# A change to a kernel

A Trainium2 kernel in raw Bass. Each change is traced through the code before it is run; then its result is given, and at the end why.

## The inputs

From the reference program:

~~~python
D_MODEL = 1024
BATCH = 1
SEQ = 512
DEPTH = 1
SB_HEADS = 8
SB_HEAD_DIM = 64
SB_WIDTH = SB_HEADS * SB_HEAD_DIM
SB_BLOCK = 128
GDN_HEADS = 4
GDN_HEAD_DIM = 128
GDN_WIDTH = GDN_HEADS * GDN_HEAD_DIM
GDN_CHUNK = 64
CONV_K = 4
EPS = 1e-6
SPLIT_SIZES = (3 * SB_WIDTH, SB_WIDTH, 3 * GDN_WIDTH, GDN_WIDTH, GDN_HEADS, GDN_HEADS, D_MODEL, D_MODEL)
N_IN = 3 * SB_WIDTH + SB_WIDTH + 3 * GDN_WIDTH + GDN_WIDTH + 2 * GDN_HEADS + 2 * D_MODEL
DIFF_HEADS = 4
DIFF_HEAD_DIM = 64
DIFF_WIDTH = DIFF_HEADS * 2 * DIFF_HEAD_DIM
FOX_HEADS = 8
FOX_HEAD_DIM = 64
FOX_WIDTH = FOX_HEADS * FOX_HEAD_DIM
MIX_WIDTH = DIFF_WIDTH + FOX_WIDTH
IN_COLS = 3 * DIFF_WIDTH + 3 * FOX_WIDTH + FOX_HEADS
D_FF = 4 * D_MODEL
N_BUCKETS = 32
MAX_DISTANCE = 128
Q_BLOCK = 128
NEG = -1e30
_drawn_inputs = setup_inputs
def setup_inputs(seed=0):
    out = dict(first_inputs(seed))
    for name, value in second_inputs(seed + 1).items():
        if name != "x":
            out[name + "_2"] = value
    return out
def setup_inputs(seed=0):
    import zlib
    import numpy as np
    out = dict(_drawn_inputs(seed))
    spreads = {}
    factors = {'b_f_2': 39.216, 'lam_q1_2': 26.158, 'lam_k1_2': 2.782, 'lam_q2_2': 8.0, 'lam_k2_2': 8.0}
    for name, (base, spread) in spreads.items():
        noise = np.random.default_rng([zlib.crc32(name.encode()), seed]).standard_normal(out[name].shape)
        drawn = base * np.exp(spread * noise) if base else spread * noise
        out[name] = __import__('jax').numpy.asarray(drawn.astype(out[name].dtype))
    for name, factor in factors.items():
        out[name] = (out[name] * factor).astype(out[name].dtype)
    return out
~~~

## The kernel

This version passes the check below. Parts that the changes do not touch are left out, as marked.

~~~python
import numpy as np
import concourse.bass as bass
from concourse import mybir
F32 = mybir.dt.float32
F32R = mybir.dt.float32r
BF16 = mybir.dt.bfloat16
ALU = mybir.AluOpType
ACT = mybir.ActivationFunctionType
AXX = mybir.AxisListType.X
P = 128
T, D = 512, 1024
NT, KT = T // P, D // P
# ... lines 13 to 24 left out
SLABS_A = 0
SLABS_MERGE = 32
SLABS_BRANCH = 48
SLABS_OUT = 56
SLABS_B = 64
# ... lines 30 to 62 left out
class Memory:
    def __init__(self, nc):
# ... lines 65 to 112 left out
        self.banks = [nc.alloc_psum_tensor(f"bank{b}", [P, T], F32).ap() for b in range(8)]
# ... lines 114 to 143 left out
        self.q_sq = take("q_sq", [P, T])
# ... lines 145 to 178 left out
class Signals:
    def __init__(self, nc):
# ... lines 181 to 200 left out
        self.q_sq, self.k_norm, self.k_gate = one("q_sq"), one("k_norm"), one("k_gate")
# ... lines 202 to 204 left out
        self.state_ps, self.state, self.w_set = one("state_ps"), one("state"), one("w_set")
        self.o_sum, self.o_dve, self.o_act, self.ogd_lo = one("o_sum"), one("o_dve"), one("o_act"), one("ogd_lo")
# ... lines 207 to 233 left out
def sync_program(nc, t, out, m, s):
# ... lines 235 to 255 left out
    for n in range(32):
# ... lines 257 to 267 left out
        tall(SLABS_A + n, w1, w1, A_COLS[c] + i * P, 4)
# ... lines 269 to 330 left out
            f = slice(512 * half, 512 * half + 512)
            sp.wait_ge(s.row_added, 2 * (8 + j) + half + 1)
            sp.dma_start(out[0, j * P:(j + 1) * P, f], m.x1[:, j, f]).then_inc(s.out, 16)
    sp.wait_ge(s.out, 16 * 2 * NT)
def tensor_program(nc, m, s):
    pe = nc.tensor
    banks, mat = m.banks, m.mat
    ident = mat["ident"]
    class Tall:
        def __init__(self, slab, tiles, bank_free, done=0):
            self.slab, self.tiles, self.bank_free, self.at = slab, tiles, bank_free, 24 * done
        def to(self, end):
            while self.at < end:
                tile, term = divmod(self.at, 24)
                k, part = divmod(term, 3)
                n, bank = self.slab + tile, banks[tile % 2]
                if term == 0:
                    pe.wait_ge(s.slab_lo[n % 4], n // 4 + 1)
                    self.bank_free(tile)
                a, b = PARTS[part]
                p = pe.matmul(bank, m.slab_k8(n % 4)[:, a, k, :], m.hT[:, b, k, :], start=term == 0, stop=term == 23)
                if term == 23:
                    p.then_inc(s.slab_done[n % 4], 1)
                self.at += 1
        def rest(self):
            self.to(24 * self.tiles)
    def norm_transposes(scr, r, half):
        pe.wait_ge(s.n_scaled, 4 * r + 2 * half + 2)
        if half:
            pe.wait_ge(s.hT_lo, 16 * r + 8)
        for k in range(KT):
            o = banks[NORM_BANKS[r][half][k // 2]][:, HALF * (k % 2):HALF * (k % 2) + HALF]
            for j in range(2):
                p = pe.transpose(chunk(o, j), scr[:, 2 * half + j, k * P:(k + 1) * P], ident)
            if k % 2:
                p.then_inc(s.n_T, 1)
    def half_tiles(r, slab, half, tiles=(0, 1, 2, 3)):
        f = slice(HALF * half, HALF * half + HALF)
        for tile in tiles:
            n, bank = slab + tile, banks[tile_bank(r, tile)]
            if half == 0:
                pe.wait_ge(s.slab_lo[n % 4], n // 4 + 1)
            for k in range(KT):
                if tile == 0:
                    pe.wait_ge(s.hT_lo, 16 * r + 8 * half + max(k + 1, 2))
                for part, (a, b) in enumerate(PARTS):
                    p = pe.matmul(bank[:, f], m.slab_k8(n % 4)[:, a, k, :], m.hT[:, b, k, f], start=k == 0 and part == 0, stop=k == 7 and part == 2)
            if half == 1:
                p.then_inc(s.slab_done[n % 4], 1)
    def narrow(w, acc):
        for k in range(KT):
            for b in range(2):
                p = pe.matmul(acc[0:64, :], w[:, k, :], m.hT[:, b, k, :], start=k == 0 and b == 0, stop=k == KT - 1 and b == 1)
        return p
    def narrow_rows(sums, acc):
        for j in range(NT):
            p = pe.matmul(acc[:, j * 8:(j + 1) * 8], sums[:, j * P:(j + 1) * P], mat["eye32"][0:64, 0:8], start=True, stop=True)
        return p
    pe.wait_ge(s.w_zero, 2)
    zeros = m.wab_s.rearrange("p k n -> p (k n)")
    for _ in range(14):
        pe.matmul(banks[3], zeros[:, 0:P], zeros, start=True, stop=True)
    pe.wait_ge(s.rows_in, 16 * 6)
    pe.transpose(banks[2][:, 0:73], m.stage[0:73, :], ident[0:73, 0:73]).then_inc(s.cols_T, 1)
    pe.wait_ge(s.cols, 1)
    norm_transposes(m.scr, 0, 0)
    half_tiles(0, SLABS_A, 0, (0, 1))
    norm_transposes(m.scr, 0, 1)
    half_tiles(0, SLABS_A, 0, (2, 3))
    half_tiles(0, SLABS_A, 1)
    def tile_a_free(first):
        def wait(tile):
            if (first + tile) // 2:
                pe.wait_ge(s.tile_a[tile % 2], (first + tile) // 2)
        return wait
    tiles = Tall(SLABS_A, 8, tile_a_free(0), 4)
    pe.wait_ge(s.small_dve, 1)
    narrow(m.wab_s, banks[5]).then_inc(s.small_pe, 1)
    pe.wait_ge(s.small_in, 16 * 10)
    pe.matmul(banks[4][0:4, 0:384], m.rel, m.hot, start=True, stop=True).then_inc(s.cols_T, 1)
# ... lines 411 to 417 stand in the diff
        p = pe.matmul(gb[:, n, 0:16].rearrange("p (h c) -> p h c", h=4), mat[name], m.gates[:, :, 0, :], start=True, stop=True)
    p.then_inc(s.small_pe, 1)
    tiles.rest()
    qT, kT, bv, bk, kd, qg, intra, MT, Ca, Cb, X, XT, PP, misc, tmp, gate = m.gbuf
    S = misc[:, 0:P]
    Cs, CX = (Ca, Cb), (tmp, PP)
    def delta_decay(i):
        if i:
            pe.wait_ge(s.o_dve, 4 * (i - 1) + 1)
        else:
            pe.wait_ge(s.small_act, 10)
        pe.wait_ge(s.decay_in, 2 * i + 1)
        pe.matmul(banks[7], mat["ones"], Ca, start=True, stop=True).then_inc(s.delta_ps, 1)
# ... lines 431 to 437 stand in the diff
            p = pe.transpose(chunk(banks[6], c), chunk(kT, c), ident)
        p.then_inc(s.delta_ps, 1)
    def delta_v_rows(i):
        pe.wait_ge(s.v_dve, 2 * i + 2)
        pe.wait_ge(s.decay_exp, 3 * i + 1)
        for c in range(4):
            p = pe.transpose(chunk(banks[7], c), chunk(PP, c), ident)
        p.then_inc(s.delta_ps, 1)
    def delta_gram(i):
        if i:
            pe.wait_ge(s.o_act, 4 * (i - 1) + 2)
        else:
            pe.wait_ge(s.small_act, 7)
        for c in range(4):
            p = pe.matmul(chunk(banks[5], c), chunk(kT, c), chunk(kT, c), start=True, stop=True)
        p.then_inc(s.delta_ps, 1)
        pe.wait_ge(s.q_dve, 2 * i + 2)
        pe.wait_ge(s.bk_kd, 2 * (i + 1))
        for c in range(4):
            p = pe.matmul(chunk(banks[6], c), chunk(kT, c), chunk(qT, c), start=True, stop=True)
        p.then_inc(s.delta_ps, 1)
    def delta_gram_T(i):
        pe.wait_ge(s.gram_set, 2 * i + 1)
        for c in range(4):
            p = pe.transpose(chunk(banks[5], c), chunk(X, c), ident)
        p.then_inc(s.delta_ps, 1)
    def delta_level_first(i, l):
        C, w = Cs[l % 2], 1 << l
        pe.wait_ge(s.lev_c, 3 * i + l - 3)
        pe.wait_ge(s.inv, 7 * i + 2 * (l - 3))
        for c in range(4):
            o = banks[5][:, c * 64:(c + 1) * 64].rearrange("p (b w) -> p b w", w=w)
            p = pe.matmul(o, chunk(C, c), by_level(chunk(X, c), l)[:, :, 0, :], start=True, stop=True)
        p.then_inc(s.lev_ps, 1)
    def delta_level_second(i, l):
        Y, w = CX[l % 2], 1 << l
        pe.wait_ge(s.lev_y, 3 * i + l - 3)
        pe.wait_ge(s.lev_zero, 3 * i + l - 3)
        if l == LEVELS[0]:
            pe.wait_ge(s.k_gate, 3 * i + 3)
            pe.wait_ge(s.gram_set, 2 * i + 2)
        for c in range(4):
            o = banks[6][:, c * 64:(c + 1) * 64].rearrange("p (b w) -> p b w", w=w)
            p = pe.matmul(o, chunk(Y, c), by_level(chunk(XT, c), l)[:, :, 1, :], start=True, stop=True)
        if l < LEVELS[-1]:
            for c in range(4):
                o = banks[7][:, c * 64:(c + 1) * 64].rearrange("p (b w) -> p b w", w=w)
                p = pe.matmul(o, chunk(XT, c), by_level(chunk(Y, c), l)[:, :, 0, :], start=True, stop=True)
        p.then_inc(s.lev_ps, 1)
    def delta_solve(i):
        pe.wait_ge(s.inv, 7 * (i + 1))
        for c in range(4):
            p = pe.matmul(chunk(banks[5], c), chunk(XT, c), chunk(bv, c), start=True, stop=True)
        p.then_inc(s.state_ps, 1)
        for c in range(4):
            p = pe.matmul(chunk(banks[7], c), chunk(bk, c), chunk(XT, c), start=True, stop=True)
        p.then_inc(s.state_ps, 1)
    def delta_from_state(i, c):
        pe.wait_ge(s.state, 7 * i + 2 * c)
        pe.wait_ge(s.w_set, i + 1)
        pe.matmul(banks[5][:, 0:P], chunk(Cb, c), S, start=True, stop=True).then_inc(s.state_ps, 1)
        pe.wait_ge(s.qg, i + 1)
        pe.matmul(chunk(banks[7], c), S, chunk(qg, c), start=True, stop=False)
    def delta_chunk(i, c):
        pe.wait_ge(s.state, 7 * i + 2 * c + 1)
        pe.wait_ge(s.w_set, i + 1)
        p = pe.matmul(chunk(banks[7], c), chunk(Ca, c), chunk(intra, c), start=c == 0, stop=True)
        if c < 3:
            pe.matmul(banks[6][:, 0:P], chunk(kd, c), chunk(Ca, c), start=True, stop=True).then_inc(s.state_ps, 1)
        else:
            p.then_inc(s.state_ps, 1)
    def delta_o_sum(i):
        pe.wait_ge(s.o_dve, 4 * i + 2)
        pe.matmul(banks[5], mat["ones"], tmp, start=True, stop=True).then_inc(s.o_sum, 1)
    qc, kc, vn, La, Lb, pa, pb, Csa, Csb, sgate = m.sbuf
    def stick_v_rows(i):
        if i:
            pe.wait_ge(s.osb_dve, 2 * i)
        else:
            pe.wait_ge(s.cols, 2)
# ... lines 518 to 548 left out
    for i in range(3):
        tiles = Tall(SLABS_A + 8 * (i + 1), 8, tile_a_free(8 * (i + 1)))
# ... lines 551 to 622 left out
    tiles = Tall(SLABS_MERGE, 16, merge_free)
# ... lines 624 to 697 left out
        for bank, src, k0 in ((ba, m.osb, 0), (bb, m.ogd, 4)):
# ... lines 699 to 711 left out
    def half_by_tokens(slab, src, half_banks, scr, r):
        for pair in range(2):
            for q in range(4):
                n = slab + q
# ... lines 716 to 729 left out
    def next_halves(slab, scr, r):
        half_tiles(r, slab, 0)
        norm_transposes(scr, r, 1)
        half_tiles(r, slab, 1)
# ... lines 734 to 747 left out
    tiles = Tall(SLABS_B, 6, tile_b_free(0), 4)
# ... lines 749 to 859 left out
        tiles = Tall(SLABS_B + 6 * (i + 1), 6, tile_b_free(6 * (i + 1)))
# ... lines 861 to 925 left out
        def to(self, end):
            while self.at < end:
                next(self.steps)
                self.at += 1
    i = 3
    tiles = HeadsOut()
# ... lines 932 to 1029 left out
def scalar_program(nc, t, m, s):
    act = nc.scalar
    banks = m.banks
    def split(n):
        q = n % 4
        act.wait_ge(s.filled[q], 32 * (n // 4 + 1))
        if n >= 4:
            act.wait_ge(s.slab_done[q], n // 4)
        act.copy(m.ring[:, q, 0, :], m.raw_ring[:, q, :]).then_inc(s.slab_hi[q], 1)
    def norm_squares(r, j, src, scr, col):
        act.activation(scr[:, j, :], src[:, j, :], ACT.Square, accum_out=m.stat[:, col + j:col + j + 1]).then_inc(s.n_sq, 1)
# ... lines 1041 to 1068 left out
    split(SLABS_A)
# ... lines 1070 to 1074 left out
    split(SLABS_A + 1)
# ... lines 1076 to 1078 left out
    split(SLABS_A + 2)
    act.wait_ge(s.n_rstd, 8)
    act.activation(m.scr[:, 3, :], m.x1[:, 3, :], ACT.Copy, scale=m.stat[:, 3:4]).then_inc(s.n_scaled, 1)
    split(SLABS_A + 3)
    norm_high(0, 1, m.prew_col)
    def tile_a(g, early=False):
        n, b = g % 8, g % 2
        slab = SLABS_A + g
        if g > 1 and not early:
            split(slab + 2)
        act.wait_ge(s.slab_done[slab % 4], slab // 4 + 1)
# ... lines 1090 to 1100 left out
                act.wait_ge(s.g_dve, 2 * i)
        dst = m.raw_tiles[n][:, ::-1] if n in (4, 5) else m.raw_tiles[n]
        act.copy(dst, banks[tile_bank(0, g)]).then_inc(s.tile_a[b], 1)
    qT, kT, bv, bk, kd, qg, intra, MT, Ca, Cb, X, XT, PP, misc, tmp, gate = m.gbuf
    CX = (tmp, PP)
    def q_tile(i):
        return MT if i else tmp
    def v_tile(i):
        return bv if i else X
    def delta_q_log(i):
        if i:
            act.wait_ge(s.lev_c, 3 * i)
        act.wait_ge(s.conv, 12 * i + 4)
        log_of_sigmoid(q_tile(i), qT, s.q_sig, 4 * i)
    def delta_k_log(i):
        if i:
            act.wait_ge(s.state_ps, 9 * i - 7)
        act.wait_ge(s.conv, 12 * i + 8)
        log_of_sigmoid(XT, kT, s.k_sig, 4 * i)
    def delta_v_log(i):
        act.wait_ge(s.conv, 12 * i + 12)
        log_of_sigmoid(v_tile(i), PP, s.v_sig, 4 * i)
    def delta_q_square(i):
        if i:
            act.wait_ge(s.o_dve, 4 * (i - 1) + 2)
        act.wait_ge(s.q_dve, 2 * i + 2)
        act.activation(m.q_sq, qT, ACT.Square, scale=P * EPS ** 0.5).then_inc(s.q_sq, 1)
    def delta_k_norm(i):
        ks = m.k_stat
        act.wait_ge(s.delta_ps, 6 * i + 1)
        for c in range(4):
            p = act.activation(chunk(XT, c), chunk(banks[6], c), ACT.Square, accum_out=ks[:, 0, c:c + 1])
        p.then_inc(s.k_norm, 1)
        act.wait_ge(s.k_norm, 4 * i + 1)
        act.activation(ks[:, 0, :], ks[:, 0, :], ACT.Ln, bias=m.eps_c).then_inc(s.k_norm, 1)
        act.wait_ge(s.k_norm, 4 * i + 2)
        act.activation(ks[:, 1, :], ks[:, 0, :], ACT.Exp, scale=-0.5).then_inc(s.k_norm, 1)
        act.activation(ks[:, 2, :], ks[:, 0, :], ACT.Exp, scale=-1.0).then_inc(s.k_norm, 1)
    tile_a(0)
    act.wait_ge(s.wab_in, 16)
    act.wait_ge(s.w_zero, 2)
    act.copy(m.wab_s[:, :, 0:8], m.wab.rearrange("p (k n) -> p k n", k=8)).then_inc(s.small_act, 1)
    tile_a(2)
    tile_a(1)
    delta_q_log(0)
    delta_k_log(0)
    delta_v_log(0)
    act.wait_ge(s.small_dve, 8)
    act.activation(m.stat[:, 62:64], m.stat[:, 60:62], ACT.Exp).then_inc(s.small_act, 1)
    tile_a(3)
    act.wait_ge(s.small_dve, 13)
    act.activation(m.sp_e, m.sp_z, ACT.Abs).then_inc(s.small_act, 1)
    exponential(tmp, s.q_dve, 1, s.q_sig)
    act.wait_ge(s.small_act, 3)
    act.activation(m.sp_e, m.sp_e, ACT.Exp, scale=-1.0).then_inc(s.small_act, 1)
    act.wait_ge(s.small_act, 4)
    act.activation(m.sp_e, m.sp_e, ACT.Ln, bias=m.one_c).then_inc(s.small_act, 1)
    act.activation(m.ea, m.alog, ACT.Exp).then_inc(s.small_act, 1)
    exponential(XT, s.k_dve, 1, s.k_sig)
    act.activation(m.be, m.ab[:, :, 4:8], ACT.Exp, scale=-1.0).then_inc(s.small_act, 1)
    exponential(X, s.v_dve, 1, s.v_sig)
    split(SLABS_A + 6)
    split(SLABS_A + 7)
    act.wait_ge(s.small_pe, 3)
    gb = banks[7].rearrange("p (a n) -> p a n", a=8)
    act.copy(m.gcum, gb[:, 0, 0:16].rearrange("p (h c) -> p h c", h=4))
    for n in range(3):
        act.activation(m.gates[:, :, 2 + n, :], gb[:, n, 0:16].rearrange("p (h c) -> p h c", h=4), ACT.Exp).then_inc(s.small_act, 1)
    def delta_decay(i):
        act.wait_ge(s.decay_diff, 2 * i + 2)
        act.activation(misc, banks[7], ACT.Exp).then_inc(s.decay_exp, 1)
        act.activation(Cb, Cb, ACT.Exp, scale=-1.0).then_inc(s.decay_exp, 1)
        act.activation(Ca, Ca, ACT.Exp).then_inc(s.decay_exp, 1)
    def delta_mT(i):
        act.wait_ge(s.delta_ps, 6 * (i + 1))
        act.copy(MT, banks[5]).then_inc(s.mT_set, 1)
    def delta_level(i, l):
        w = 1 << l
        act.wait_ge(s.lev_ps, 6 * i + 2 * (l - 3) - 1)
        act.copy(by_level(CX[l % 2], l)[:, :, 0, :], banks[5][:, 0:T // 2].rearrange("p (cb w) -> p cb w", w=w)).then_inc(s.lev_y, 1)
# ... lines 1181 to 1189 stand in the diff
        act.activation(tmp, tmp, ACT.Exp, scale=-0.5).then_inc(s.o_act, 1)
    def delta_out_high(i):
        act.wait_ge(s.o_dve, 4 * i + 4)
        act.copy(m.ogd[:, 0, i, :], X).then_inc(s.o_act, 1)
    qc, kc, vn, La, Lb, pa, pb, Csa, Csb, sgate = m.sbuf
    def stick_v(i):
        act.wait_ge(s.sb_T, i + 1)
        act.copy(vn, banks[4]).then_inc(s.sb_v, 1)
    def stick_soft(i, t_):
        w = (t_ + 1) * P
        for h in range(2):
            act.wait_ge(s.sb_z[h], 4 * i + t_ + 1)
            log_of_sigmoid((pa, pb)[h][:, 0:w], banks[2 + h][:, 0:w], s.sb_act[h], 16 * i + 4 * t_)
    def stick_exp(i, t_):
        w = (t_ + 1) * P
        for h in range(2):
            act.wait_ge(s.sb_x[h], 4 * i + t_ + 1)
            act.activation((pa, pb)[h][:, 0:w], (La, Lb)[h][:, 0:w], ACT.Exp).then_inc(s.sb_act[h], 1)
    def stick_weights(i, t_):
        w = (t_ + 1) * P
        for h in range(2):
            act.wait_ge(s.sb_wT[h], 4 * i + t_ + 1)
            act.copy((Csa, Csb)[h][:, 0:w], banks[2 + h][:, 0:w]).then_inc(s.sb_w[h], 1)
    def stick_gate(i):
        log_of_sigmoid(sgate, m.rawsb[:, 3, :], s.sbg_sig, 4 * i)
        exponential(sgate, s.sbg_dve, 2 * i + 1, s.sbg_sig)
    def stick_out(i):
        act.wait_ge(s.osb_dve, 2 * i + 1)
        act.copy(m.osb[:, 0, i, :], La).then_inc(s.osb_hi, 1)
    for g in range(4, 8):
        tile_a(g, early=g < 6)
    for i in range(3):
        g = 8 * (i + 1)
        delta_k_norm(i)
        stick_soft(i, 0)
        tile_a(g)
        stick_exp(i, 0)
        stick_v(i)
        stick_weights(i, 0)
        delta_decay(i)
        delta_q_square(i)
        stick_soft(i, 1)
        stick_exp(i, 1)
        delta_mT(i)
        tile_a(g + 1)
        stick_weights(i, 1)
        tile_a(g + 2)
        log_of_sigmoid(gate, m.rawg, s.g_sig, 4 * i)
        stick_soft(i, 2)
        exponential(gate, s.g_dve, 2 * i + 1, s.g_sig)
        delta_level(i, 4)
        tile_a(g + 3)
        stick_exp(i, 2)
        stick_gate(i)
        delta_level(i, 5)
        stick_weights(i, 2)
        stick_soft(i, 3)
        delta_level(i, 6)
        delta_q_log(i + 1)
        tile_a(g + 4)
        stick_exp(i, 3)
        exponential(MT, s.q_dve, 2 * i + 3, s.q_sig)
        delta_w(i)
        delta_k_log(i + 1)
        delta_v_log(i + 1)
        stick_weights(i, 3)
        tile_a(g + 5)
# ... lines 1257 to 1264 stand in the diff
    def merge_tile(n):
        slab = SLABS_MERGE + n
        split(slab + 2)
        if n:
            exponential(merge_dst(n - 1), s.mg_min, n, s.mg_sig)
        act.wait_ge(s.slab_done[slab % 4], slab // 4 + 1)
        if n == 4:
            act.wait_ge(s.steps, 120)
        if n == 8:
            act.wait_ge(s.conv, 48)
            act.wait_ge(s.sb_qk, 8)
            act.wait_ge(s.sb_T, 4)
            act.wait_ge(s.sbg_dve, 8)
            act.wait_ge(s.g_dve, 8)
        log_of_sigmoid(merge_dst(n), banks[n % 2], s.mg_sig, 4 * n)
    def merge_dst(n):
        return m.sig_sb[:, n, :] if n < 8 else m.sig_gd[:, n - 8, :]
    i = 3
    delta_k_norm(i)
    merge_tile(0)
    delta_decay(i)
    delta_q_square(i)
    log_of_sigmoid(gate, m.rawg, s.g_sig, 4 * i)
    merge_tile(1)
    merge_tile(2)
    delta_mT(i)
    merge_tile(3)
    stick_soft(i, 0)
    exponential(gate, s.g_dve, 2 * i + 1, s.g_sig)
    stick_v(i)
    stick_exp(i, 0)
    merge_tile(4)
    stick_weights(i, 0)
    delta_level(i, 4)
    stick_soft(i, 1)
    stick_gate(i)
    stick_exp(i, 1)
    delta_level(i, 5)
    stick_weights(i, 1)
    merge_tile(5)
    stick_soft(i, 2)
    delta_level(i, 6)
    merge_tile(6)
    stick_exp(i, 2)
    delta_w(i)
    stick_weights(i, 2)
    stick_soft(i, 3)
    merge_tile(7)
    stick_exp(i, 3)
    merge_tile(8)
    delta_out(i)
    stick_weights(i, 3)
    delta_out_high(i)
    stick_out(i)
    for n in range(9, 16):
        merge_tile(n)
    exponential(merge_dst(15), s.mg_min, 16, s.mg_sig)
    for c in range(8):
        split(SLABS_BRANCH + c + 2)
        act.wait_ge(s.branch, 4 * c + 3)
        act.copy(m.merged[:, 0, c, :], m.mtmp[:, c % 2, 0, :]).then_inc(s.br_hi, 1)
    def row_squares(r, j, half, bank, scr):
        f = slice(512 * half, 512 * half + 512)
        act.activation(scr[:, j, f], banks[bank], ACT.Square, accum_out=m.stat[:, 8 + 3 * j + half:9 + 3 * j + half]).then_inc(s.r_sq[half], 1)
    def norm_scale(r, j, scr):
        act.wait_ge(s.n_rstd, 2 * (4 * r + j + 1))
        act.activation(scr[:, j, :], m.x1[:, j, :], ACT.Copy, scale=m.stat[:, 4 + j:5 + j]).then_inc(s.n_scaled, 1)
    def residual(r, slab, lo_banks, hi_banks, scr, split_next, weight):
        act.wait_ge(s.slab_done[(slab - 1) % 4], (slab - 1) // 4 + 1)
        for j in range(NT):
            row_squares(r, j, 0, lo_banks[j], scr)
        for j in range(2):
            act.wait_ge(s.half_done, 3 * r + j + 1)
            row_squares(r, j, 1, hi_banks[j], scr)
        act.wait_ge(s.row_added, 8 * r + 2)
        norm_squares(r + 1, 0, m.x1, scr, 4)
        split(split_next)
        act.wait_ge(s.row_added, 8 * r + 4)
        norm_squares(r + 1, 1, m.x1, scr, 4)
        norm_scale(r + 1, 0, scr)
# ... lines 1345 to 1350 left out
        act.wait_ge(s.slab_done[(slab + 3) % 4], (slab + 3) // 4 + 1)
# ... lines 1352 to 1361 left out
    def tile_b(g):
        n, b, i = g % 6, g % 2, g // 6
        slab = SLABS_B + g
        if g > 1:
            split(slab + 2)
        act.wait_ge(s.slab_done[slab % 4], slab // 4 + 1)
# ... lines 1368 to 1423 left out
    def diff_square(i, n, r):
        t_ = DIFF_T[n][r]
        act.wait_ge(s.d_o[n], 2 * i + r + 1)
        act.activation(diff_rows[2 * n][:, 0:P], chunk(od, t_), ACT.Square, accum_out=m.stat[:, 24 + t_:25 + t_]).then_inc(s.d_act[n], 1)
# ... lines 1428 to 1574 left out
def vector_program(nc, t, m, s):
    dve = nc.vector
    banks, mat = m.banks, m.mat
# ... lines 1578 to 1602 left out
    qT, kT, bv, bk, kd, qg, intra, MT, Ca, Cb, X, XT, PP, misc, tmp, gate = m.gbuf
    S = misc[:, 0:P]
    CX = (tmp, PP)
    def delta_conv(i, n, dst):
        at = 12 * i + 4 * n
        if i:
            dve.wait_ge((s.delta_ps, s.delta_ps, s.lev_ps)[n], (6 * i - 1, 6 * i - 1, 6 * i - 2)[n])
            if n == 0:
                dve.wait_ge(s.q_sq, i)
        dve.wait_ge(s.tile_a[n % 2], 4 * i + n // 2 + 1)
        dve.tensor_scalar(dst, m.cin[:, n, 0:T], m.conv_col[:, n, 0, i:i + 1], None, ALU.mult).then_inc(s.conv, 1)
        for j in range(1, 4):
            dve.wait_ge(s.conv, at + j)
            dve.scalar_tensor_tensor(dst, m.cin[:, n, j:j + T], m.conv_col[:, n, j, i:i + 1], dst, ALU.mult, ALU.add).then_inc(s.conv, 1)
# ... lines 1617 to 1635 left out
    least(tmp, qT, s.q_sig, 3, s.q_dve)
    dve.wait_ge(s.small_dve, 6)
    dve.tensor_scalar(m.late, mat["after"], NEG, None, ALU.mult)
    dve.tensor_reduce(stat[:, 60:61], lq1, AXX, ALU.add).then_inc(s.small_dve, 1)
    dve.tensor_reduce(stat[:, 61:62], lq2, AXX, ALU.add).then_inc(s.small_dve, 1)
# ... lines 1641 to 1647 left out
    least(X, PP, s.v_sig, 3, s.v_dve)
    dve.wait_ge(s.small_dve, 10)
    dve.tensor_scalar(m.lam_c, m.lam_c, LAM_INIT, None, ALU.add).then_inc(s.small_dve, 1)
# ... lines 1651 to 1653 left out
    dve.tensor_tensor(m.sp_z, m.ab[:, :, 0:4], m.dtb.unsqueeze(1).broadcast_to([P, 4, 4]), ALU.add).then_inc(s.small_dve, 1)
    least(XT, kT, s.k_sig, 3, s.k_dve)
    times(qT, qT, tmp, s.q_sig, 4, s.q_dve)
    times(kT, kT, XT, s.k_sig, 4, s.k_dve)
    times(PP, PP, X, s.v_sig, 4, s.v_dve)
    dve.tensor_scalar(m.front, mat["after"], NEG, -NEG, ALU.mult, ALU.add)
    dve.wait_ge(s.small_act, 7)
    dve.scalar_tensor_tensor(m.sp_z, m.sp_z, 0.0, m.sp_e, ALU.max, ALU.add).then_inc(s.small_dve, 1)
    dve.tensor_scalar(m.be, m.be, 1.0, None, ALU.add).then_inc(s.small_dve, 1)
# ... lines 1663 to 1677 left out
            p.then_inc(s.decay_diff, 1)
    def delta_keys(i):
        ks = m.k_stat
        if i == 0:
            dve.wait_ge(s.small_dve, 18)
        dve.wait_ge(s.k_norm, 4 * (i + 1))
        dve.tensor_tensor(ks[:, 4:6, :], m.gates[:, i, 1:3, :], ks[:, 2:3, :].broadcast_to([P, 2, 4]), ALU.mult).then_inc(s.k_gate, 1)
        dve.tensor_tensor(ks[:, 3, :], m.gates[:, i, 1, :], ks[:, 1, :], ALU.mult).then_inc(s.k_gate, 1)
        dve.tensor_tensor(v4(kd), v4(banks[6]), along(m.gates[:, i, 3, :]), ALU.mult).then_inc(s.bk_kd, 1)
        dve.wait_ge(s.k_gate, 3 * i + 1)
        dve.tensor_tensor(v4(bk), v4(banks[6]), along(ks[:, 5, :]), ALU.mult).then_inc(s.bk_kd, 1)
    def delta_values(i):
        dve.wait_ge(s.delta_ps, 6 * i + 3)
        dve.wait_ge(s.k_gate, 3 * i + 2)
        dve.tensor_tensor(v4(bv), v4(banks[7]), along(m.k_stat[:, 3, :]), ALU.mult).then_inc(s.k_gate, 1)
    def delta_gram(i):
        dve.wait_ge(s.delta_ps, 6 * i + 4)
        dve.wait_ge(s.decay_in, 2 * i + 2)
        for b in range(4):
            r = slice(32 * b, 32 * b + 32)
            dve.tensor_tensor(v4(m.diag)[r], v4(banks[5])[r, :, r], v4(Cb)[r, :, r], ALU.mult).then_inc(s.diag, 1)
        dve.tensor_tensor(X, banks[5], Cb, ALU.mult).then_inc(s.gram_set, 1)
        dve.wait_ge(s.diag, 7 * i + 4)
        dve.transpose(m.multipliers[:, 0:BLOCK - 1, :].rearrange("p k (cs c) -> p k cs c", c=BLOCK),
                      m.diag.rearrange("p (cs k) -> p k cs", k=BLOCK)[:, 0:BLOCK - 1, :].unsqueeze(3)
                      .broadcast_to([P, BLOCK - 1, 8, BLOCK])).then_inc(s.diag, 1)
        dve.wait_ge(s.decay_exp, 3 * i + 3)
        dve.wait_ge(s.delta_ps, 6 * i + 5)
        dve.tensor_tensor(intra, banks[6], Ca, ALU.mult).then_inc(s.gram_set, 1)
        dve.wait_ge(s.gram_set, 2 * i + 2)
        dve.tensor_copy(m.diag_invT, mat["eye32"]).then_inc(s.diag, 1)
    def delta_substitute(i, first, last):
        rows, product = (x.rearrange("p (cs c) -> p cs c", c=BLOCK) for x in (m.diag_invT, m.multipliers[:, BLOCK - 1, :]))
        if first == 0:
            dve.wait_ge(s.diag, 7 * i + 5)
            dve.wait_ge(s.diag, 7 * i + 6)
        for k in range(first, last):
            at = 30 * i + 2 * k
            factor = m.multipliers[:, k, :].rearrange("p (cs c) -> p cs c", c=BLOCK)[:, :, k + 1:]
            if k:
                dve.wait_ge(s.steps, at)
            dve.tensor_tensor(product[:, :, k + 1:], factor, rows[:, :, k:k + 1].broadcast_to([P, 8, BLOCK - 1 - k]), ALU.mult).then_inc(s.steps, 1)
            dve.wait_ge(s.steps, at + 1)
            dve.tensor_tensor(rows[:, :, k + 1:], rows[:, :, k + 1:], product[:, :, k + 1:], ALU.subtract).then_inc(s.steps, 1)
    def delta_blocks(i):
        def whole(x):
            return x.rearrange("p (c b x) -> p c b x", c=4, b=4)
        def in_blocks(x):
            return v4(x).unsqueeze(2).broadcast_to([P, 4, 4, 32])
        block32 = mat["block32"].rearrange("p (b x) -> p b x", b=4).unsqueeze(1).broadcast_to([P, 4, 4, 32])
        dve.wait_ge(s.steps, 30 * (i + 1))
        dve.transpose(m.diag_inv, m.diag_invT).then_inc(s.diag, 1)
        dve.tensor_tensor(whole(XT), in_blocks(m.diag_invT), block32, ALU.mult).then_inc(s.inv, 1)
        dve.wait_ge(s.diag, 7 * i + 7)
        dve.wait_ge(s.delta_ps, 6 * (i + 1))
        dve.tensor_tensor(whole(X), in_blocks(m.diag_inv), block32, ALU.mult).then_inc(s.inv, 1)
    def delta_zero(i, l):
        dve.memset(by_level(CX[l % 2], l)[:, :, 1, :], 0.0).then_inc(s.lev_zero, 1)
    def delta_level(i, l):
        w = 1 << l
        dve.wait_ge(s.lev_ps, 6 * i + 2 * (l - 3))
        half = by_level(XT, l)[:, :, 1, :]
        dve.tensor_tensor(half, half, banks[6][:, 0:T // 2].rearrange("p (cb w) -> p cb w", w=w), ALU.subtract).then_inc(s.inv, 1)
        if l < LEVELS[-1]:
            half = by_level(X, l)[:, :, 0, :]
            dve.tensor_tensor(half, half, banks[7][:, 0:T // 2].rearrange("p (cb w) -> p cb w", w=w), ALU.subtract).then_inc(s.inv, 1)
    def delta_u(i):
        dve.wait_ge(s.state_ps, 9 * i + 1)
        dve.tensor_copy(Ca, banks[5]).then_inc(s.state, 1)
    def delta_state(i, c):
        dve.wait_ge(s.state_ps, 9 * i + 2 * c + 3)
        if c == 0:
            dve.wait_ge(s.qg, i + 1)
            dve.tensor_copy(S, banks[6][:, 0:P]).then_inc(s.state, 1)
        else:
            dve.scalar_tensor_tensor(S, S, m.gates[:, i, 4, c:c + 1], banks[6][:, 0:P], ALU.mult, ALU.add).then_inc(s.state, 1)
        dve.wait_ge(s.state_ps, 9 * i + 2 * c + 4)
        dve.tensor_tensor(chunk(Ca, c + 1), chunk(Ca, c + 1), banks[5][:, 0:P], ALU.subtract).then_inc(s.state, 1)
    def delta_out(i):
        dve.wait_ge(s.state_ps, 9 * i + 9)
# ... lines 1758 to 1764 stand in the diff
        dve.tensor_tensor(X, X, gate, ALU.mult).then_inc(s.o_dve, 1)
    def delta_out_low(i):
        dve.wait_ge(s.o_act, 4 * i + 4)
        dve.tensor_tensor(m.ogd[:, 1, i, :], X, m.ogd[:, 0, i, :].bitcast(F32), ALU.subtract).then_inc(s.ogd_lo, 1)
    qc, kc, vn, La, Lb, pa, pb, Csa, Csb, sgate = m.sbuf
    def stick_qk(i):
        if i:
            dve.wait_ge(s.osb_dve, 2 * i - 1)
        dve.wait_ge(s.tile_a[1], 4 * i + 2)
        dve.wait_ge(s.tile_a[0], 4 * i + 3)
        dve.tensor_scalar(qc, m.rawsb[:, 0, :], 64 ** -0.5, None, ALU.mult).then_inc(s.sb_qk, 1)
        dve.tensor_copy(kc, m.rawsb[:, 1, :]).then_inc(s.sb_qk, 1)
    def stick_soft(i, t_):
        w = (t_ + 1) * P
        at = 4 * i + t_
        for h in range(2):
            dve.wait_ge(s.sb_act[h], 4 * at + 1)
            dve.tensor_scalar((La, Lb)[h][:, 0:w], banks[2 + h][:, 0:w], 0.0, None, ALU.max).then_inc(s.sb_l[h], 1)
        for h in range(2):
            if at:
                dve.wait_ge(s.sb_av[h], at)
            dve.wait_ge(s.sb_act[h], 4 * at + 3)
            dve.wait_ge(s.sb_l[h], 2 * at + 1)
            dve.tensor_tensor_scan((Csa, Csb)[h][:, 0:w], (La, Lb)[h][:, 0:w], (pa, pb)[h][:, 0:w], 0.0, ALU.add, ALU.add).then_inc(s.sb_l[h], 1)
        for h in range(2):
            dve.wait_ge(s.sb_l[h], 2 * at + 2)
            dve.tensor_tensor((La, Lb)[h][:, 0:w], banks[2 + h][:, 0:w], (Csa, Csb)[h][:, 0:w], ALU.subtract).then_inc(s.sb_x[h], 1)
    def stick_gate(i):
        least(sgate, m.rawsb[:, 3, :], s.sbg_sig, 4 * i + 3, s.sbg_dve)
        times(sgate, m.rawsb[:, 3, :], sgate, s.sbg_sig, 4 * i + 4, s.sbg_dve)
    def stick_out(i):
        dve.wait_ge(s.sb_av[0], 4 * (i + 1))
        dve.wait_ge(s.sb_av[1], 4 * (i + 1))
        dve.wait_ge(s.sbg_dve, 2 * i + 2)
        dve.tensor_tensor(La, sgate, banks[4], ALU.mult).then_inc(s.osb_dve, 1)
    def stick_out_low(i):
        dve.wait_ge(s.osb_hi, i + 1)
        dve.tensor_tensor(m.osb[:, 1, i, :], La, m.osb[:, 0, i, :].bitcast(F32), ALU.subtract).then_inc(s.osb_dve, 1)
    for i in range(3):
        if i == 0:
            stick_qk(i)
        delta_keys(i)
        stick_soft(i, 0)
        delta_decay(i)
        delta_values(i)
        stick_soft(i, 1)
        delta_gram(i)
        delta_zero(i, 4)
        delta_substitute(i, 0, 15)
        delta_blocks(i)
        least(gate, m.rawg, s.g_sig, 4 * i + 3, s.g_dve)
        stick_soft(i, 2)
        delta_level(i, 4)
        times(qg, qT, misc, s.decay_exp, 3 * i + 1, s.qg)
        delta_zero(i, 5)
        delta_zero(i, 6)
        times(gate, m.rawg, gate, s.g_sig, 4 * i + 4, s.g_dve)
        stick_gate(i)
        delta_conv(i + 1, 0, qT)
        delta_level(i, 5)
        delta_conv(i + 1, 1, kT)
        stick_soft(i, 3)
        delta_level(i, 6)
        least(MT, qT, s.q_sig, 4 * i + 7, s.q_dve)
        delta_u(i)
        delta_conv(i + 1, 2, PP)
        delta_state(i, 0)
        least(XT, kT, s.k_sig, 4 * i + 7, s.k_dve)
        delta_state(i, 1)
        least(bv, PP, s.v_sig, 4 * i + 7, s.v_dve)
        times(qT, qT, MT, s.q_sig, 4 * i + 8, s.q_dve)
        delta_state(i, 2)
        stick_out(i)
        delta_out(i)
        times(kT, kT, XT, s.k_sig, 4 * i + 8, s.k_dve)
        if i < 2:
            stick_qk(i + 1)
        stick_out_low(i)
        delta_out_low(i)
        times(PP, PP, bv, s.v_sig, 4 * i + 8, s.v_dve)
# ... lines 1845 to 1882 left out
    delta_out(i)
# ... lines 1884 to 1890 left out
    for c in range(8):
# ... lines 1892 to 1900 left out
        dve.tensor_tensor(tmp2[:, 0, :], tmp2[:, 0, :], tmp2[:, 1, :], ALU.add).then_inc(s.branch, 1)
        dve.wait_ge(s.br_hi, c + 1)
        dve.tensor_tensor(m.merged[:, 1, c, :], tmp2[:, 0, :], m.merged[:, 0, c, :].bitcast(F32), ALU.subtract).then_inc(s.branch, 1)
    def row_sum(r, j):
# ... lines 1905 to 1907 left out
        dve.tensor_tensor(st[:, 2:3], st[:, 0:1], st[:, 1:2], ALU.add).then_inc(s.row_sum, 1)
# ... lines 1909 to 1911 left out
    def row_add(r, j, lo_bank, hi_bank):
# ... lines 1913 to 1915 left out
        for half, bank in enumerate((lo_bank, hi_bank)):
            f = slice(512 * half, 512 * half + 512)
            dve.scalar_tensor_tensor(m.x1[:, j, f], banks[bank], st[:, 2:3], m.x1[:, j, f], ALU.mult, ALU.add).then_inc(s.row_added, 1)
# ... lines 1919 to 1937 left out
    for h in range(4):
        dve.tensor_tensor(m.bias_w[:, h, 384:512], m.bias_w[:, h, 384:512], mat["causal"], ALU.add).then_inc(s.small_dve, 1)
# ... lines 1940 to 1946 left out
    dve.tensor_tensor(fz, banks[6][:, 0:32].rearrange("p (t h) -> p t h", t=4), m.bfb.unsqueeze(1).broadcast_to([P, 4, 8]), ALU.add).then_inc(s.small_dve, 1)
# ... lines 1948 to 1959 left out
    def diff_max(i, n, r, part, bank):
# ... lines 1961 to 1968 left out
        dve.tensor_tensor_reduce(out=diff_rows[2 * n + part][:, 0:w], in0=banks[bank][:, 0:w], in1=m.bias_w[:, i, T - w:T], scale=1.0,
                                 scalar=-3.0e38, op0=ALU.add, op1=ALU.max, accum_out=mx).then_inc(s.d_max[n], 1)
        dve.wait_ge(s.d_max[n], at + 1)
        dve.tensor_scalar(mx, mx, -1.0, None, ALU.mult).then_inc(s.d_max[n], 1)
    def diff_weights(i, n, r):
# ... lines 1974 to 1986 left out
        dve.scalar_tensor_tensor(a, b, st[:, 5:6], a, ALU.mult, ALU.add).then_inc(sem, 1)
# ... lines 1988 to 1997 left out
    def fox_max(i, h, t_):
# ... lines 1999 to 2004 left out
        dve.tensor_tensor_reduce(out=fox_rows[h][:, 0:w], in0=banks[6 + h][:, 0:w], in1=m.cum[:, 2 * (i % 2) + h, 0:w], scale=1.0,
                                 scalar=-3.0e38, op0=ALU.add, op1=ALU.max, accum_out=mx).then_inc(s.f_dve[h], 1)
# ... lines 2007 to 2130 left out
def gpsimd_program(nc, m, s):
    pool = nc.gpsimd
    mat, stat = m.mat, m.stat
    def split(n):
        q = n % 4
        pool.wait_ge(s.slab_hi[q], n // 4 + 1)
        pool.tensor_tensor(m.ring[:, q, 1, :], m.raw_ring[:, q, :], m.ring[:, q, 0, :].bitcast(F32), ALU.subtract).then_inc(s.slab_lo[q], 1)
    def rstd(dst, n, ready, value, done, before):
        w = dst.shape[1]
        pool.wait_ge(ready, value)
        pool.tensor_scalar(dst, dst, 1.0 / n, EPS, ALU.mult, ALU.add).then_inc(done, 1)
# ... lines 2142 to 2150 left out
    def residual(r, slab):
# ... lines 2152 to 2155 left out
        split(slab)
        split(slab + 1)
        split(slab + 2)
        row_rstd(r, 2)
        row_rstd(r, 3)
        split(slab + 3)
# ... lines 2162 to 2174 left out
    def delta_gates(i):
        if i:
            pool.wait_ge(s.state_ps, 9 * i)
# ... lines 2178 to 2192 left out
    for i in range(3):
        n = SLABS_A + 8 * (i + 1) + 2
# ... lines 2195 to 2238 left out
    for j in range(NT):
        st = stat[:, 8 + 3 * j:11 + 3 * j]
        pool.wait_ge(s.r_sq[0], 8 + j + 1)
        pool.tensor_scalar(st[:, 2:3], st[:, 0:1], 1.0 / D, EPS, ALU.mult, ALU.add).then_inc(s.row_sum, 1)
# ... lines 2243 to 2270 left out
~~~

## The check

Each version is built for the chip and then run in the instruction-level simulator with its race detector on. The run must end, and the outputs must be finite and agree with the reference within bounds. A version can fail by a data race, a semaphore race, a deadlock, NaN or inf, wrong values, a read of memory that it has not written, or a refusal by the build. The simulator fills memory that was never written with NaN and refuses most reads of bytes that still belong to an earlier tile.

## Change 1, to the kernel above

~~~diff
--- before.py
+++ after.py
@@ -411,7 +411,7 @@
     tiles.to(112)
     pe.wait_ge(s.small_dve, 9)
     narrow_rows(m.ab_sums, banks[6]).then_inc(s.small_pe, 1)
-    tiles.to(133)
+    tiles.to(142)
     pe.wait_ge(s.small_dve, 17)
     gb = banks[7].rearrange("p (a n) -> p a n", a=8)
     for n, name in enumerate(("upper", "after", "ones")):
@@ -431,7 +431,7 @@
     def delta_k_rows(i):
         pe.wait_ge(s.k_dve, 2 * i + 2)
         if i:
-            pe.wait_ge(s.state, 7 * i - 1)
+            pe.wait_ge(s.o_dve, 4 * (i - 1) + 2)
         else:
             pe.wait_ge(s.small_dve, 12)
         for c in range(4):
@@ -1181,9 +1181,12 @@
     def delta_w(i):
         act.wait_ge(s.state_ps, 9 * i + 2)
         act.copy(Cb, banks[7]).then_inc(s.w_set, 1)
-    def delta_out(i):
+    def delta_out(i, slab=None):
         act.wait_ge(s.o_dve, 4 * i + 1)
-        act.activation(tmp, X, ACT.Square).then_inc(s.o_act, 1)
+        act.wait_ge(s.state, 7 * i + 6)
+        act.activation(banks[6], X, ACT.Square).then_inc(s.o_act, 1)
+        if slab is not None:
+            split(slab)
         act.wait_ge(s.o_sum, i + 1)
         act.activation(tmp, banks[5], ACT.Ln, bias=m.eps_q, scale=1.0 / P).then_inc(s.o_act, 1)
         act.wait_ge(s.o_act, 4 * i + 2)
@@ -1257,8 +1260,7 @@
         exponential(XT, s.k_dve, 2 * i + 3, s.k_sig)
         exponential(bv, s.v_dve, 2 * i + 3, s.v_sig)
         stick_out(i)
-        split(SLABS_A + g + 8)
-        delta_out(i)
+        delta_out(i, SLABS_A + g + 8)
         tile_a(g + 6, early=True)
         delta_out_high(i)
         tile_a(g + 7)
@@ -1758,7 +1760,7 @@
         dve.tensor_copy(X, banks[7]).then_inc(s.o_dve, 1)
         dve.wait_ge(s.o_act, 4 * i + 1)
         dve.wait_ge(s.q_sq, i + 1)
-        dve.tensor_tensor(tmp, tmp, m.q_sq, ALU.add).then_inc(s.o_dve, 1)
+        dve.tensor_tensor(tmp, banks[6], m.q_sq, ALU.add).then_inc(s.o_dve, 1)
         dve.wait_ge(s.o_act, 4 * i + 3)
         dve.scalar_tensor_tensor(X, X, m.gnw_col, tmp, ALU.mult, ALU.mult).then_inc(s.o_dve, 1)
         dve.wait_ge(s.o_dve, 4 * i + 3)
~~~

### Trace

1. The hunks, in order.
 - `tiles.to(133)` becomes `tiles.to(142)` in `tensor_program`. It touches first-group slabs, `banks[tile % 2]` and the place of the gate matmuls into `banks[7]`.
 - `delta_k_rows` for i > 0 waits `s.o_dve, 4 * (i - 1) + 2` in place of `s.state, 7 * i - 1`. It guards `banks[6]`.
 - Scalar `delta_out` gains a `slab` argument and a wait `s.state, 7 * i + 6`. The square goes to `banks[6]` instead of `tmp`, and a `split` may follow it.
 - The loop's `split(SLABS_A + g + 8)` moves from before `delta_out` to inside it.
 - Vector `delta_out` adds `banks[6]` and `m.q_sq` into `tmp`.

2. Tile advance. `Tall(SLABS_A, 8, tile_a_free(0), 4)` starts at `at = 96`, tile 4. The value 112 lies in tile 4. Tile 5 covers terms 120 to 143. Both 133 and 142 stop inside tile 5, so its term-0 waits (`slab_lo` and `tile_a[1]` >= 2) are met on the way in either version. Nine more matmuls are issued with no new wait. Term 143, which increments `slab_done`, stays in `tiles.rest()`. The gate matmuls target `banks[7]` and these target `banks[1]`. Nothing changes beyond timing.

3. Who else holds `banks[6]` when the square is written? In group i the last printed users are `delta_chunk` c = 0, 1, 2, each writing `banks[6][:, 0:P]`, and the reads in vector `delta_state`. Counting `s.state`:
 - `delta_u` gives 7i+1.
 - c = 0 gives 7i+2 (S copy) and 7i+3.
 - c = 1 gives 7i+4 and 7i+5.
 - c = 2 gives 7i+6 (the S update, which reads `banks[6]`) and 7i+7.
 So the wait for 7i+6 is exactly the completion of the last `banks[6]` read: 6 for i = 0, 13 for i = 1, 27 for i = 3. That read itself waited on `state_ps` 9i+7, so the write by TensorE is ordered too. At c = 3, `delta_chunk` does not touch the bank.

4. Is the new read ordered? Vector has `dve.wait_ge(s.o_act, 4 * i + 1)` before the add. The o_act count per group is Square (+1), Ln (+2), Exp (+3), high copy (+4). The Square still carries the first increment, so the add waits for its completion. For i = 0 the value is 1; for i = 2 it is 9. The split placed after the square increments `slab_hi`, not `o_act`, so the count holds.

5. Legality. ScalarE may write 4-byte elements to PSUM, and `banks` are F32. The Trainium skill's PSUM page allows a VectorE instruction at most one tensor input from PSUM: `banks[6]` is the only one, because `m.q_sq` comes from `take` beside the SBUF buffers and was already paired with `tmp`. The shape [P, T] in F32 is 512 columns, 2 KiB, one bank. The square fills the whole bank, so the add reads no column left over from `banks[6][:, 0:P]`.

6. `tmp` is now first written by Vector instead of Scalar. Could an earlier accessor of `tmp` still be running? `tmp` is `CX[0]`, used at levels 4 and 6. Scalar writes it in `delta_level`, TensorE waits `lev_y` and reads it in `delta_level_second`, and that increments `lev_ps`. Vector's `delta_level(i, 6)` waits `lev_ps` 6i+6, so both the Scalar write and the TensorE reads precede the new write. In the previous group, Scalar's Exp into `tmp` was awaited through `o_act` 4(i-1)+3. In group 0 `tmp` also held the query sigmoid, whose Scalar work is awaited by `times(qT, qT, tmp, s.q_sig, 4, s.q_dve)`.

7. After the add, `delta_o_sum` waits `o_dve` 4i+2 before reading `tmp`, and Scalar's Ln waits `o_sum` i+1 before overwriting it. These links are unchanged. Scalar's Square reads X after `o_dve` 4i+1, and Vector rewrites X only after `o_act` 4i+3.

8. Next writer of `banks[6]`: `delta_k_rows(i)` transposes. It waits `o_dve` 4(i-1)+2, the completion of the add that reads the bank: 2, 6, 10 for i = 1, 2, 3. What did the removed `state` wait cover? It was 7(i-1)+6, the S update. The add waited on `o_act` 4(i-1)+1, and that Square waited on the same state value, so the old edge survives through two semaphores. `delta_gram`'s second part and the level matmuls into the bank come after `delta_k_rows` in the solve sequence and have their own waits.

9. Does the new TensorE wait risk a cycle? `delta_k_rows(i)` already waits `k_dve` 2i+2. In Vector's loop that increment belongs to `times(kT, kT, XT, ...)`, which stands after `delta_out(i - 1)`. Vector reaches it only after the waits on `o_act` 4(i-1)+3, and hence on `o_sum`. The new value is therefore older than one already required, and no new cycle can arise.

10. The moved split. n = SLABS_A + g + 8 is 16, 24, 32. It waits `slab_done[0]` for slab n-4, the fifth tile of the running eight. Scalar has already run `tile_a(g + 5)`, which waits for the sixth tile's completion. Matmuls complete in program order, so the fifth is done. The `filled` wait is the old one, reached later. Could the Square wait on something needing slab n? It needs `state_ps` 9i+9 and `stick_out`, while slab n is the first tile of the following list (`SLABS_A + 8 * (i + 2)`, or `SLABS_MERGE` for 32). The printed dependencies of group i use slabs below n. The Pool order around the split is left out. `tile_a(g + 6, early=True)` still skips its own split, and `tile_a(g + 7)` splits slab g+9 afterwards, keeping the order.

11. Last group. Scalar calls `delta_out(i)` with no slab after `merge_tile(8)`. `merge_tile` reads `banks[n % 2]`, and stick work uses banks 2, 3 and 4, so none of these meet `banks[6]`. The first use of `banks[6]` after group 3 lies in lines left out; the printed `delta_o_sum(3)` waits `o_dve` 14 on TensorE, which orders anything issued behind it.

12. Values: Square of X is the same fp32 quantity, and the sum lands in `tmp` as before. The new waits, on `state` and `o_dve`, are thresholds on monotonic counters from one engine each, so no semaphore ambiguity arises from them. The riskiest access is the Square into `banks[6]`. It is closed in front by `act.wait_ge(s.state, 7 * i + 6)` and behind by `pe.wait_ge(s.o_dve, 4 * (i - 1) + 2)`. The forecast is a pass, with the remaining doubt in the unprinted users of bank 6 after the last group.

Verdict before the run: it passes the check (chance of passing: 90 in 100).

### Result

The version passed the check. It also gave the right result on a Trainium2 chip.

## Why change 1 passed

A near version failed with a data race:

~~~text
PsumBankConflict: PSUM bank conflict (core 0): Activation READ(bank7) and the earlier DVE READ(bank7) both use PSUM bank 7, partitions 0-31, and nothing orders them: the earlier instruction is DVE instruction #183 and engine Activation is only synchronized with DVE instructions through #182.
Prior Instruction I-9332 : DVE TensorCopy wait:S[state_ps]>=9 out=[dt.float32@g10_107_set:[[512, 128], [1, 512]]] in=[dt.float32@bank7_set:[[512, 128], [1, 512]]]  update:S[o_dve]++1
Current Instruction I-7176 : ACT Activation wait:S[state]>=6 out=[dt.float32@bank6_set:[[512, 128], [1, 512]]] in=[dt.float32@bank7_set:[[512, 128], [1, 512]], 0, 1, 0] func=ActivationFunctionType.Square  update:S[o_act]++1
~~~

From that version to this one:

~~~diff
--- before.py
+++ after.py
@@ -425,5 +425,4 @@
         if i:
             pe.wait_ge(s.o_dve, 4 * (i - 1) + 1)
-            pe.wait_ge(s.o_act, 4 * (i - 1) + 1)
         else:
             pe.wait_ge(s.small_act, 10)
@@ -1184,7 +1183,7 @@
         act.copy(Cb, banks[7]).then_inc(s.w_set, 1)
     def delta_out(i, slab=None):
-        act.wait_ge(s.state_ps, 9 * i + 9)
+        act.wait_ge(s.o_dve, 4 * i + 1)
         act.wait_ge(s.state, 7 * i + 6)
-        act.activation(banks[6], banks[7], ACT.Square).then_inc(s.o_act, 1)
+        act.activation(banks[6], X, ACT.Square).then_inc(s.o_act, 1)
         if slab is not None:
             split(slab)
~~~

The near version broke in scalar `delta_out`, where the square's operands met two PSUM banks. It read `banks[7]` after `act.wait_ge(s.state_ps, 9 * i + 9)`. Vector's `dve.tensor_copy(X, banks[7])` waits for the same count, so both started from one event with nothing between them. The message names that pair: DVE instruction #183 and the Activation with `S[state]>=6`, both reading bank 7.

The rule comes from the message and from the Trainium skill's PSUM page: two engines may not touch one bank and quadrant at once, reads against reads included.

Here the square reads `X`, which that copy produces, after `act.wait_ge(s.o_dve, 4 * i + 1)`, the copy's own increment. Scalar no longer enters bank 7 at this point, so `delta_decay` needs only `s.o_dve` for its next write of the bank.

The new use of `banks[6]` is closed on each side. `act.wait_ge(s.state, 7 * i + 6)` covers Vector's last state read. `dve.wait_ge(s.o_act, 4 * i + 1)` puts the add after the square. `pe.wait_ge(s.o_dve, 4 * (i - 1) + 2)` holds the next key transposes until the add ends. Dropping any of these three was not run.

The trace in hindsight. The forecast was right. Steps 3, 4 and 8 decided it, with the wait on `o_dve` 4i+1 noted in step 7. Recounted: the last state read of bank 6 gives `state` 6, 13, 20, 27 for the four groups; the square gives `o_act` 1, 5, 9, 13; `delta_k_rows` waits for 2, 6, 10; terms 133 to 141 lie in tile 5; the moved split takes 16, 24, 32. The trace did not single out bank 7, where the near version failed, though its step 7 quotes the order that matters. The pass settles step 11's doubt about unprinted users of bank 6 for the simulator's checks, and the order of Pool's work left open in step 10.

To carry over. When a ScalarE operation is moved onto a PSUM bank, list the other engines' reads of that bank as well as their writes, and check that a wait covers the completion of each, directly or through another engine's waits, not just the matmul that both readers wait for.
